# A change to a kernel

A Trainium2 kernel in Tile. Each change is traced through the code before it is run; then its result is given, and at the end why.

## The inputs

From the reference program:

~~~python
D_MODEL = 1024
BATCH = 1
SEQ = 512
DEPTH = 1
GRID_W = 64
EPS = 1e-6
NEG_INF = -1e30
NA_HEADS = 8
NA_HEAD_DIM = 64
NA_WIN_H = 8
NA_WIN_W = 16
NA_QBLOCK_W = 16
NA_BAND_W = NA_QBLOCK_W + NA_WIN_W
NA_WIDTH = NA_HEADS * NA_HEAD_DIM
MLA_HEADS = 8
MLA_QK_NOPE = 64
MLA_QK_ROPE = 32
MLA_V_DIM = 64
MLA_Q_LORA = 256
MLA_KV_LORA = 128
MLA_QBLOCK = 128
MLA_WIDTH = MLA_HEADS * MLA_V_DIM
ROPE_THETA = 10000.0
MIX_WIDTH = NA_WIDTH + MLA_WIDTH
D_IN = 3 * NA_WIDTH + MLA_Q_LORA + MLA_KV_LORA + MLA_QK_ROPE
D_FF = 2816
kernel_name = "hybrid_na_mla_macaron_block"
_drawn_inputs = setup_inputs
def setup_inputs(seed: int = 0) -> dict:
    key = jax.random.key(seed)
    ks = iter(jax.random.split(key, 32))
    def w(shape, fan_in):
        return jax.random.normal(next(ks), shape, jnp.float32) * (fan_in ** -0.5)
    def gain(n):
        return 1.0 + 0.05 * jax.random.normal(next(ks), (DEPTH, n), jnp.float32)
    L = DEPTH
    return {
        "x": jax.random.normal(next(ks), (BATCH, SEQ, D_MODEL), jnp.float32),
        "ffn1_pre_g": gain(D_MODEL),
        "ffn1_w_gu": w((L, D_MODEL, 2 * D_FF), D_MODEL),
        "ffn1_w_down": w((L, D_FF, D_MODEL), D_FF),
        "ffn1_post_g": gain(D_MODEL),
        "mix_pre_g": gain(D_MODEL),
        "w_in": w((L, D_MODEL, D_IN), D_MODEL),
        "na_rpb": 0.1 * jax.random.normal(next(ks), (L, NA_HEADS, 2 * NA_WIN_H - 1, 2 * NA_WIN_W - 1), jnp.float32),
        "mla_q_norm_g": gain(MLA_Q_LORA),
        "mla_w_uq": w((L, MLA_Q_LORA, MLA_HEADS * (MLA_QK_NOPE + MLA_QK_ROPE)), MLA_Q_LORA),
        "mla_kv_norm_g": gain(MLA_KV_LORA),
        "mla_w_ukv": w((L, MLA_KV_LORA, MLA_HEADS * (MLA_QK_NOPE + MLA_V_DIM)), MLA_KV_LORA),
        "na_out_norm_g": gain(NA_WIDTH),
        "mla_out_norm_g": gain(MLA_WIDTH),
        "w_out": w((L, MIX_WIDTH, D_MODEL), MIX_WIDTH),
        "mix_post_g": gain(D_MODEL),
        "ffn2_pre_g": gain(D_MODEL),
        "ffn2_w_gu": w((L, D_MODEL, 2 * D_FF), D_MODEL),
        "ffn2_w_down": w((L, D_FF, D_MODEL), D_FF),
        "ffn2_post_g": gain(D_MODEL),
    }
def setup_inputs(seed=0):
    import zlib
    import numpy as np
    out = dict(_drawn_inputs(seed))
    spreads = {}
    factors = {'ffn2_post_g': 3.595}
    for name, (base, spread) in spreads.items():
        noise = np.random.default_rng([zlib.crc32(name.encode()), seed]).standard_normal(out[name].shape)
        drawn = base * np.exp(spread * noise) if base else spread * noise
        out[name] = __import__('jax').numpy.asarray(drawn.astype(out[name].dtype))
    for name, factor in factors.items():
        out[name] = (out[name] * factor).astype(out[name].dtype)
    return out
~~~

## The kernel

This version passes the check below. Parts that the changes do not touch are left out, as marked.

~~~python
import math
from bisect import bisect_left, bisect_right
from contextlib import ExitStack
from heapq import heapify, heappop, heappush
import numpy as np
import concourse.bass as bass
import concourse.tile as tile
from concourse import mybir
from concourse._compat import with_exitstack
F32 = mybir.dt.float32
F32R = mybir.dt.float32r
AF = mybir.ActivationFunctionType
ALU = mybir.AluOpType
AX = mybir.AxisListType
P = 128
D = 1024
S = 512
NT = S // P
KD = D // P
FF = 2816
NFC = FF // P
GW = 64
GR = 8
EPS = 1e-6
NH = 8
TAIL = 3
class Ring:
    def __init__(self, items):
        self.items = items
        self.i = 0
    def get(self):
        r = self.items[self.i % len(self.items)]
        self.i += 1
        return r
class Plan:
    ahead, margin = 250, 0
    TAIL = {"ACT": 95, "DVE": 75, "POOL": 45, "PE": 176}
    LAG = {"ACT": 60, "DVE": 50, "POOL": 85, "PE": 120, "SP": 60}
    def __init__(self, tc):
        self.tc, self.ops, self.maps, self.lead = tc, [], {}, 0
        nc = tc.nc
        self.engines = {"ACT": nc.scalar, "DVE": nc.vector, "POOL": nc.gpsimd, "PE": nc.tensor, "SP": nc.sync}
    def engine(self, name):
        plan = self
        class Engine:
            def __getattr__(self, op):
                return lambda *a, **k: plan.add(name, op, a, k)
        return Engine()
    @staticmethod
    def runs(x):
        name, ap = x.tensor.name, [list(d) for d in x.ap]
        kind = name.rsplit("_", 1)[0]
        if kind in ("h1", "h2", "gd0", "gd1"):
            n = math.prod(c for _, c in ap)
            return [((kind, 0), [(x.offset, x.offset + n)])]
        if kind not in ("m32", "memr", "psum"):
            return []
        pitch, parts = ap[0]
        p0, o = divmod(x.offset, pitch)
        runs = [(o, o + 1)]
        for step, c in sorted(ap[1:], key=lambda d: abs(d[0])):
            if step == 0 or c == 1:
                continue
            lo, hi = runs[0][0], runs[-1][1]
            if abs(step) <= hi - lo:
                a, b = (0, step * (c - 1))[:: 1 if step > 0 else -1]
                runs = [(lo + a, hi + b)]
            else:
                runs = sorted((a + step * i, b + step * i) for i in range(c) for a, b in runs)
        if kind == "psum":
            return [((kind, 0), sorted({(a // 512 * 512, (b + 511) // 512 * 512) for a, b in runs}))]
        halves = [i for i in range(2) if p0 < 64 * i + 64 and p0 + parts > 64 * i]
        return [((kind, i), runs) for i in halves]
    def touch(self, n, key, lo, hi, write, deps):
        starts, pieces = self.maps.setdefault(key, ([0], [(None, ())]))
        for x in (lo, hi):
            i = bisect_right(starts, x) - 1
# ... lines 78 to 80 left out
        for i in range(bisect_left(starts, lo), bisect_left(starts, hi)):
            w, readers = pieces[i]
            if w is not None and w != n:
                deps.add(w)
            if write:
                deps.update(r for r in readers if r != n)
                pieces[i] = (n, ())
            elif not readers or readers[-1] != n:
                pieces[i] = (w, readers + (n,))
    def add(self, eng, op, a, k):
        is_ap = lambda x: hasattr(x, "ap") and hasattr(x, "offset")
        outs = [x for x in (*a[:1], k.get("out"), k.get("accum_out")) if x is not None and is_ap(x)]
        ins = [x for x in (*a[1:], *(v for n, v in k.items() if n not in ("out", "accum_out"))) if is_ap(x)]
        n, deps = len(self.ops), set()
        for x in ins:
# ... lines 96 to 102 left out
        cols = max(math.prod(c for _, c in list(x.ap)[1:]) for x in outs[:1] + ins)
        kind = lambda x: x.tensor.name.rsplit("_", 1)[0]
        size = math.prod(c for _, c in list(outs[0].ap))
        big = [x for x in ins if math.prod(c for _, c in list(x.ap)[1:]) > 1]
# ... lines 107 to 115 left out
        else:
# ... lines 117 to 121 left out
            fix += 90 * (AF.Exp in a) + 1280 * (cols == 1 and (AF.Exp in a or AF.Silu in a)) + 45 * (op == "scalar_tensor_tensor")
            if k.get("accum_out") is not None:
                fix += 195 if eng == "ACT" else 75
            busy = fix + per * cols - tail
            in_psum = sum(kind(x) == "psum" for x in big + outs)
            lock = in_sb > 1 or in_sb and (eng == "POOL" or not in_psum and eng == "DVE")
        self.ops.append((eng, op, a, k, deps, busy, tail, lock, dma, self.lead))
    def place(self, prio, back):
        ops, n = self.ops, len(self.ops)
        left, after = self.left[back][:], self.after[back]
# ... lines 132 to 137 left out
        for i in range(n):
            if not left[i]:
                heappush(soon[ops[i][0]], (0.0, prio[i], i))
        done = 0
        while done < n:
# ... lines 143 to 157 left out
            if lk:
                s = max(s, lock)
                lock = s + busy
            if e == "PE" and not back:
                if s > idle + 1900:
                    warm = s + 3400
# ... lines 164 to 183 left out
            else:
                end = s + busy + (0 if back else tail)
            start[i] = s if not back else -(end if xfer else s + busy)
            done += 1
            for j in after[i]:
                same = ops[j][0] == e and not xfer
                est[j] = max(est[j], s + busy if same else end + (self.LAG[e] + ops[j][6] if back else self.LAG[ops[j][0]]))
                left[j] -= 1
                if not left[j]:
                    heappush(soon[ops[j][0]], (est[j], prio[j], j))
            self.span = max(free.values())
        return start
    def issue(self, rounds=6):
        n = len(self.ops)
        f = [[] for _ in range(n)]
        b = [list(o[4]) for o in self.ops]
        for j, d in enumerate(b):
            for i in d:
                f[i].append(j)
        self.after = f, b
        self.left = [len(x) for x in b], [len(x) for x in f]
        prio, best = list(range(n)), None
        for r in range(rounds):
            start = self.place(prio, 0)
            if best is None or self.span < best[0]:
                best = self.span, start
            late = self.place([-s for s in start], 1)
            prio = [p - o[9] for p, o in zip(late, self.ops)]
        for i in sorted(range(n), key=lambda i: (best[1][i], i)):
            eng, op, a, k = self.ops[i][:4]
            r = getattr(self.engines[eng], op)(*a, **k)
            self.tc.keep_in_program_order(r)
def r_(ap):
    return ap.bitcast(F32R)
@with_exitstack
def hybrid_block(ctx, tc, A, out):
    nc = tc.nc
    plan = Plan(tc)
    ACT, DVE, POOL, PE, SP = (plan.engine(e) for e in ("ACT", "DVE", "POOL", "PE", "SP"))
    NCOL, N32 = 53184, 14144
    sb = ctx.enter_context(tc.tile_pool(name="sb", bufs=1))
    pp = ctx.enter_context(tc.tile_pool(name="pp", bufs=1, space=bass.MemoryType.PSUM))
    dp = ctx.enter_context(tc.tile_pool(name="dp", bufs=1, space=bass.MemoryType.DRAM))
    m32 = sb.tile([P, N32], F32, name="m32")
    mem = sb.tile([P, NCOL - N32], F32R, name="memr").bitcast(F32)
    at = [0, 0]
    psum = pp.tile([P, 8 * 512], F32, name="psum")
    h1 = dp.tile([S, D], F32, name="h1")
    h2 = dp.tile([S, D], F32, name="h2")
    gd = [dp.tile([NFC * P, S], F32, name=f"gd{i}") for i in range(2)]
    def bank(i, n=512):
        return psum[:, i * 512 : i * 512 + n]
    def new(n):
        at[0] += n
        assert at[0] <= N32
        return m32[:, at[0] - n : at[0]]
    def newr(n):
        at[1] += n
        assert at[1] <= NCOL - N32
        return mem[:, at[1] - n : at[1]]
    ident = new(P)
    tokt = new(NT * 64).rearrange("p (n c) -> p n c", n=NT)
    gout = new(8)
    ones = new(2)
    ors = [new(8) for _ in range(2)]
    nhalf = new(1)
    zero = new(1)
    stat = Ring([new(8) for _ in range(24)])
    raws = Ring([new(1024) for _ in range(3)])
    his = Ring([newr(1024) for _ in range(4)])
    los = Ring([newr(1024) for _ in range(4)])
    big = new(5248)
    gbuf, scr = big[:, :2048], big[:, 2048:]
    def cut(n, k, o=0):
        return Ring([scr[:, o + i * n : o + (i + 1) * n] for i in range(k)])
    tmps = cut(1024, 3)
    sqr = scr[:, 2688:3200]
    bst = Ring([new(8) for _ in range(8)])
    gbs = Ring([gbuf[:, :1024], gbuf[:, 1024:]])
    hall = new(4096)
    h = [hall[:, n * 1024 : (n + 1) * 1024] for n in range(NT)]
    tbl = h[3][:, 512:]
    mask = h[2][:, 512:768]
    tts = [new(1024)]
    R0 = at[1]
    def reg(o, n):
        assert R0 + o + n <= NCOL - N32
        return mem[:, R0 + o : R0 + o + n]
    xb = [0, 4096]
    def xt(k, t0, t1):
        out = []
        for a in range(2):
            o = a * 2048 + k * 256
            if t1 <= 256 or t0 >= 256:
                out.append(reg(xb[t0 // 256] + o + t0 % 256, t1 - t0))
            else:
                v = reg(xb[0] + o, 256)
                out.append(bass.AP(tensor=v.tensor, offset=v.offset, ap=[v.ap[0], [xb[1] - xb[0], 2], [1, 256]]))
        return out
    DVE.memset(nhalf, -0.5)
    DVE.memset(ones, 1.0)
    DVE.memset(zero, 0.0)
    def load_g(name, n=1024):
        t = gbs.get()
        v = A[name]
        SP.dma_start(t[:, :n], bass.AP(tensor=v.tensor, offset=v.offset, ap=[[0, P], [1, n]]))
        return t
    def split(dst_hi, dst_lo, src, eng=DVE):
        ACT.copy(r_(dst_hi), src)
        n = src.shape[-1]
        for c in [slice(i, i + 512) for i in range(0, n, 512)] if eng is POOL else [slice(0, n)]:
            eng.tensor_tensor(r_(dst_lo[..., c]), src[..., c], dst_hi[..., c], ALU.subtract)
    def fetch(src, n=1024):
        raw = raws.get()[:, :n]
        SP.dma_start(raw, src)
        return raw
    def load_w(src, n=1024, eng=DVE, raw=None, to=None):
        raw = fetch(src, n) if raw is None else raw
        hi, lo = to or (his.get()[:, :n], los.get()[:, :n])
        split(hi, lo, raw, eng)
        return hi, lo
    def mm(ps, a, b, start, stop):
        return PE.matmul(ps, r_(a), r_(b), start=start, stop=stop, skip_group_check=True)
    def mm3(ps, a, b, start, stop):
        mm(ps, a[0], b[0], start, False)
        mm(ps, a[0], b[1], False, False)
        mm(ps, a[1], b[0], False, stop)
    def rstd(ms, st=stat):
        r = st.get()[:, 0:1]
        POOL.tensor_tensor(r, ms, nhalf, ALU.pow)
        return r
    def row_rms(src, scratch, scale, eps, st=stat):
        s = st.get()
        ACT.activation(scratch, src, AF.Square, scale=scale, accum_out=s[:, 0:1])
        DVE.tensor_scalar(s[:, 1:2], s[:, 0:1], eps, None, ALU.add)
        return rstd(s[:, 1:2], st)
    def norm(n, g, t=None, sq=None, st=stat):
        t = tmps.get() if t is None else t
        r = row_rms(h[n], t if sq is None else sq, 1.0 / 32, EPS, st)
        DVE.scalar_tensor_tensor(t, h[n], r, g, ALU.mult, ALU.mult)
        return t
    def put_xT(n, t, banks, raw=None):
        for hf in range(2):
            b = bank(banks[hf])
# ... lines 328 to 336 left out
            ]
            split(d[0], d[1], bv)
            if raw is not None:
                ACT.copy(raw[:, hf * 512 : hf * 512 + 512], b)
    def ffn(w_gu, w_dn, gpost, on_tile, L, first, resid, mid_tile=None, rs=None):
        direct, steps = L["direct"], L["steps"]
        gdr = gd[0 if rs is not None else 1].rearrange("(c p) t -> c p t", p=P)
        ws = {}
        def load_gu(c):
            for u in range(2):
                i = 2 * c + u
                hi, lo = load_w(w_gu[i], **L["own"].get(i, {}))
                ws[c, u] = (hi.rearrange("p (k j) -> p k j", k=KD), lo.rearrange("p (k j) -> p k j", k=KD))
        def gate_up(cs, spans, nxt):
            pb = {(c, u): bank((4 + 2 * c + u) % 8) for c in cs for u in range(2)}
            for i, (t0, t1) in enumerate(spans):
                for c in cs:
                    order = [(k, u) for u in range(2) for k in range(KD)]
                    for k, u in sorted(order) if c in by_k else order:
                        wh, wl = ws[c, u]
                        mm3(pb[c, u][:, t0:t1], (wh[:, k, :], wl[:, k, :]), xt(k, t0, t1),
                            k == 0 and i == 0, k == KD - 1 and i == len(spans) - 1)
            nxt()
            for c in cs:
                tm = L["tmp"].get()
                sil, g = tm[:, :512], tm[:, 512:]
                if rs is None:
                    ACT.activation(sil, pb[c, 0], AF.Silu)
                else:
                    DVE.tensor_tensor(sil, pb[c, 0], rs, ALU.mult)
                    ACT.activation(sil, sil, AF.Silu)
                    DVE.tensor_tensor(sil, sil, rs, ALU.mult)
                DVE.tensor_tensor(g, pb[c, 1], sil, ALU.mult)
                SP.dma_start(gdr[c], g)
        sums, sets = L["sums"], L["sets"]
# ... lines 372 to 374 left out
        A_ = {}
        def operands(c):
            m = sets[0 if c == direct else (NFC - 1 - c) % 3]
            sm = sums[L["order"](c)]
            if not raw4:
                o = raws.i % 3
                raw4.append(Ring([raws.items[o], tts[0], raws.items[(o + 1) % 3], raws.items[(o + 2) % 3]]))
            S1, S2, S3, S4 = (sm[:, 512 * i : 512 * i + 512] for i in range(4))
            rg, ru = raw4[0].get(), raw4[0].get()
# ... lines 384 to 399 left out
        def winograd(c):
# ... lines 401 to 403 left out
            B = L["B"]
            def prod(ps, i, b):
                ah, al_ = A_[c][i]
                bh, bl = (v.rearrange("p (k t) -> p k t", k=4) for v in B[b])
                for k in range(4):
                    ks = slice(k * P, k * P + P)
                    mm3(ps, (ah[:, ks], al_[:, ks]), (bh[:, k, :], bl[:, k, :]), k == 0, k == 3)
# ... lines 411 to 420 left out
            G, U = gates.get(), ups.get()
# ... lines 422 to 435 left out
        def after(c):
            if 0 < c < direct - 1:
                load_gu(c + 1)
            for f in steps.get(c, ()):
                f()
            if c == direct - 1:
                operands(direct)
# ... lines 443 to 459 left out
        c0, n_pairs, n_first = L["pairs"]
# ... lines 461 to 468 left out
        def load_gT(c):
            raw = half_g.get()
            SP.dma_start(raw, gdr[c])
            m = slots[c]
            gT[c] = (m[:, :512], m[:, 512:])
            split(m[:, :512], m[:, 512:], raw)
        half_g = Ring([gbuf[:, 1024:1536], gbuf[:, 1536:], tts[0][:, :512], tts[0][:, 512:]])
        def down(c, n, w, first, last, hfs=(0, 1)):
            t = slice(n * P, (n + 1) * P)
            for (a, b) in ((0, 0), (0, 1), (1, 0)):
                for hf in hfs:
                    mm(bank(at[n, hf]), gT[c][a][:, t], w[b][:, hf * 512 : hf * 512 + 512],
                       first and a + b == 0, last and a == 1)
# ... lines 482 to 517 left out
        def down_pairs():
            gs = Ring(range(4))
            W = {i: weight_operands(i, c0 + 2 * i) for i in range(4)}
# ... lines 521 to 525 left out
            def products(n, pairs, fresh):
                for i in pairs:
                    G = gate_operands(gs.get(), c0 + 2 * i, n)
                    for b, l, r in terms[:: -1 if i == n_pairs - 1 else 1]:
                        mm3(bank(b), G[l], W[i][r], b > 3 and fresh and i == 0, i == n_pairs - 1)
                    if n == 2 and 4 + i < n_pairs:
                        W[4 + i] = weight_operands(4 + i, c0 + 8 + 2 * i)
            def join(to, spare, last, back):
                p1, u2, u3 = spare
                ACT.copy(p1, bank(4))
# ... lines 536 to 611 left out
    def wino_steps(x, B, like):
        at = {"11": (0, 0), "21": (1, 0), "22": (1, 1), "T1": (0, 0), "T2": (1, 1), "T3": (0, 1), "T4": (1, 0)}
        def put(name):
            return lambda: split(like(B[name][0]), like(B[name][1]), x(*at[name]))
        def less(eng, a, b, out):
            return lambda: eng.tensor_tensor(x(*out), x(*a), x(*b), ALU.subtract)
        sums = {
            "T1": less(DVE, (0, 1), (0, 0), (0, 0)), "T3": less(DVE, (1, 1), (0, 1), (0, 1)),
            "T2": less(DVE, (1, 1), (0, 0), (1, 1)), "T4": less(DVE, (1, 0), (1, 1), (1, 0)),
        }
        return put, sums
    def tok_rows(v, n):
        return bass.AP(tensor=v.tensor, offset=v.offset + n * 16 * D, ap=[[D, 16], [GW * D, GR], [1, D]])
    def load_bias(i):
        v = A["rpb"]
        for c in range(16):
            src = bass.AP(tensor=v.tensor, offset=v.offset + i * 15 * 256 + 8 + c, ap=[[256, GR], [64, 32], [1, 32]])
            SP.dma_start(tts[i][GR * c : GR * c + GR, :], src)
# ... lines 630 to 635 left out
        PE.matmul(bank(3, P), one, one, start=True, stop=True, skip_group_check=True)
# ... lines 637 to 640 left out
    def two(c, x, k0, k1):
        v, w = x[2 * c], x[2 * c + 1]
        return bass.AP(tensor=v.tensor, offset=v.offset + k0 * P,
                       ap=[v.ap[0], [w.offset - v.offset, 2], [1, (k1 - k0) * P]])
    def load_wx(c, k0, k1, eng=SP):
        eng.dma_start(two(c, wraw, k0, k1), A["ffn1_w_gu"][2 * c : 2 * c + 2].rearrange("u p c -> p u c")[:, :, k0 * P : k1 * P])
    def split_wx(c, k0, k1, eng=ACT):
        hi, lo, src = (two(c, x, k0, k1) for x in (his.items, los.items, wraw))
        if eng is ACT:
            ACT.copy(r_(hi), src)
        else:
            DVE.tensor_copy(r_(hi), src)
        DVE.tensor_tensor(r_(lo), src, hi, ALU.subtract)
    def load_xT(k0, k1):
        SP.dma_start(xall[:, k0:k1, :], A["xT"][k0:k1].rearrange("k p t -> p k t"))
    def split_xT(k):
        hi, lo = (
            bass.AP(tensor=v.tensor, offset=v.offset, ap=[v.ap[0], [xb[1] - xb[0], 2], [1, 256]])
            for v in (reg(xb[0] + a * 2048 + k * 256, 256) for a in range(2))
        )
        src = xraw[k].rearrange("p (a t) -> p a t", a=2)
        ACT.activation(r_(hi), src, AF.Copy, scale=gcol[:, k : k + 1])
        DVE.scalar_tensor_tensor(r_(lo), src, gcol[:, k : k + 1], hi, ALU.mult, ALU.subtract)
# ... lines 664 to 698 left out
    def all_rows(b, v, o):
        parts = reg(o, 512), reg(o + 512, 512)
        split(*parts, v)
        for i in range(2):
            mm(bank(b), oner, parts[i], i == 0, i == 1)
# ... lines 704 to 717 left out
    def load_wv():
        gm.append(load_g("mix_pre_g"))
        for u in range(4):
            o = 18432 + 2048 * u
            wv.append(load_w(A["w_v"][u], to=(reg(o, 1024), reg(o + 1024, 1024))))
    def mix_xT(n):
        put_xT(n, mixt[n], (2 * n, 2 * n + 1))
    def mid1(n):
        if n == 0:
            load_wv()
            load_bias(0)
        if n > 1:
            mix_xT(n - 2)
    def after1(n, t):
        mixt[n] = t
        SP.dma_start(h1[n * P : (n + 1) * P, :], h[n])
        mixt[n] = norm(n, gm[0], mixt[n], psum[:, 2 * n * 512 : (2 * n + 2) * 512])
    def pairs(spots):
        return {k: (reg(a, 1024), reg(b, 1024)) for k, (a, b) in spots.items()}
    his_los = mem[:, :7168]
    B1 = pairs({k: (8192 + 2048 * i, 9216 + 2048 * i) for i, k in enumerate(("11", "21", "22", "T1", "T2", "T3", "T4"))})
    def scale(k):
        return lambda: DVE.scalar_tensor_tensor(xraw[k], xraw[k], gcol[:, k : k + 1], rs, ALU.mult, ALU.mult)
    put, sums = wino_steps(lambda i, j: xall[:, 4 * i : 4 * i + 4, 256 * j : 256 * j + 256], B1,
# ... lines 742 to 757 left out
    def nb():
        return prb.get()
    V = reg(8192, 4096).rearrange("p (n c) -> p n c", n=NT)
    def put_v(V, n, ps):
        v = V[:, n, :]
        f = lambda o, s: bass.AP(tensor=v.tensor, offset=v.offset + o, ap=[v.ap[0], [256, 4], [s, 2], [1, 64]])
        split(f(0, 192), f(64, 64), ps.rearrange("p (j e d) -> p j e d", j=4, e=2))
# ... lines 765 to 767 left out
        ps = bank(2 * n)
# ... lines 769 to 777 left out
    def qk_pair(j):
        m = reg(15360 + 3200 * (j % 2), 3200)
        t4 = [m[:, 1152 + i * 512 : 1664 + i * 512] for i in range(4)]
        qk[j] = [(m[:, 0:576], t4[0], t4[1]), (m[:, 576:1152], t4[2], t4[3])]
        for u in range(2):
            wh, wl = (a.rearrange("p (k c) -> p k c", k=KD) for a in load_w(A["w_qk"][2 * j + u]))
            ps = bank(nb())
            for k in range(KD):
                mm3(ps, (wh[:, k, :], wl[:, k, :]), xt(k, 0, S), k == 0, k == KD - 1)
            for e in range(2):
                q, kh, kl = qk[j][e]
                src = ps[e * 64 : e * 64 + 64, :]
                a, b = e * 64, 64 - e * 64
                if u == 0:
                    ACT.activation(r_(q[a : a + 64, :S]), src, AF.Copy, scale=-0.125)
                    DVE.scalar_tensor_tensor(r_(q[b : b + 64, :S]), src, -0.125, q[a : a + 64, :S], ALU.mult, ALU.subtract)
                    DVE.tensor_copy(r_(q[:, S:]), q[:, 0:64])
                else:
                    ACT.copy(r_(kh[a : a + 64]), src)
                    DVE.tensor_tensor(r_(kl[a : a + 64]), src, kh[a : a + 64], ALU.subtract)
                    ACT.copy(r_(kh[b : b + 64]), src)
                    POOL.tensor_copy(r_(kl[b : b + 64]), kl[a : a + 64])
    oT = {}
    oA = reg(26624, 4096)
    Q_AT = (7168, 5120, 18432, 19456, 20480, 4096, 6144, 25600)
    W_AT = ((12288, 12800, 13312, 13824), (7168, 7680, 21504, 22016), (18432, 18944, 22528, 23040), (23552, 24064, 15872, 17920))
    sqs = [h[0][:, 512:], tts[0][:, :512]]
    def put_o(j, ps, c0=0):
        m = oA[:, j * 1024 : (j + 1) * 1024] if j < 4 else reg(Q_AT[2 * j - 7], 1024)
        oT[j] = (m[:, :512], m[:, 512:])
        g, w = j // 4, ps.shape[-1]
        hi, lo = m[:, c0 : c0 + w], m[:, 512 + c0 : 512 + c0 + w]
        ACT.activation(r_(hi), ps, AF.Copy, scale=gout[:, j : j + 1])
        DVE.scalar_tensor_tensor(r_(lo), ps, gout[:, j : j + 1], hi, ALU.mult, ALU.subtract)
        acc = sqs[g][:, c0 : c0 + w]
        def square(o):
            if g:
                POOL.tensor_tensor(o, ps, ps, ALU.mult)
            else:
                ACT.activation(o, ps, AF.Square)
        if j % 4 == 0:
            square(acc)
            return
        sq = sqr[:, c0 : c0 + w]
        square(sq)
        if j < 7:
            POOL.tensor_tensor(acc, acc, sq, ALU.add)
    def o_rstd(g, ns):
        b = bank(trb.get(), 8)
        w = 2 * len(ns)
        for i, v in enumerate((sqs[g], sqr)[: g + 1]):
            for n, t in enumerate(ns):
                PE.matmul(b[:, 2 * n : 2 * n + 2], v[:, t * P : (t + 1) * P], ones, start=i + n == 0,
                          stop=i == g, skip_group_check=True)
        s = stat.get()[:, :w]
        DVE.tensor_scalar(s, b[:, :w], 1.0 / 512, EPS, ALU.mult, ALU.add)
        r = ors[g][:, 2 * ns[0] : 2 * ns[0] + w]
        POOL.tensor_tensor(r, s, nhalf.to_broadcast([P, w]), ALU.pow)
        return ors[g][:, ::2]
    def by_column(l, k, o, outs):
        DVE.reciprocal(l[:, :k], l[:, :k])
        v = bass.AP(tensor=l.tensor, offset=l.offset, ap=[l.ap[0], [1, k], [0, 64]])
        POOL.tensor_copy(o.rearrange("p (k c) -> p k c", k=k), v)
        for n, out in enumerate(outs):
            PE.transpose(out, o[:, n * P : (n + 1) * P], ident)
    def na_bias(hd):
        tt = tts[hd // 4].rearrange("p (r j c) -> p r j c", r=GR, j=4)[:, :, hd % 4, :]
        tm = tmr.get()
        rev = tt[:, ::-1, ::-1].rearrange("p r c -> p c r")
        f = lambda x: x.rearrange("p (c r) -> p c r", r=GR)
        z = zero.to_broadcast([P, 16, GR])
        POOL.tensor_tensor(f(tm[:, :256]), f(mask), rev, ALU.subtract)
        for p, o in ((slice(0, 64), 0), (slice(64, P), 16)):
            POOL.tensor_tensor(f(tm[p, 256:]), z[p], rev[p, o : o + 16, :], ALU.subtract)
        return tm
    tmr = Ring([gbuf[:, 384 * i : 384 * i + 384] for i in range(3)])
    tms = {}
    def na_pair(j):
# ... lines 856 to 859 left out
        for e in range(2):
            hd = 2 * j + e
            for x in (hd, hd + 1):
                if x < NH and x not in tms:
                    tms[x] = na_bias(x)
            tm = tms[hd]
            q, kh, kl = heads[e]
            pt = pts.get()
            ph, pl = pt[:, :896], pt[:, 896:]
            for n in range(NT):
# ... lines 870 to 873 left out
                if n < 3:
                    for i, k in enumerate((kh, kl)):
                        mm(ps, qn, k[:, n * P : n * P + 256], i == 0, i == 1)
                    sc = half.get()
                    DVE.tensor_tensor_reduce(out=sc, in0=ps, in1=tm[:, :256], scale=1.0, scalar=3.0e38,
                                             op0=ALU.add, op1=ALU.min, accum_out=mn)
                else:
                    for i, k in enumerate((kh, kl)):
                        k = k.rearrange("p (m t) -> p m t", m=NT)[:, 0:NT:3, :]
                        mm(ps.rearrange("p (m t) -> p m t", m=2), qn, k, i == 0, i == 1)
                    sc = half.get()[:, :P]
                    for p, o in ((slice(0, 64), P), (slice(64, P), 0)):
                        DVE.tensor_tensor_reduce(out=sc[p], in0=ps[p, o : o + P], in1=tm[p, 256:], scale=1.0,
                                                 scalar=3.0e38, op0=ALU.add, op1=ALU.min, accum_out=mn[p])
                ACT.activation(sc, sc, AF.Exp, bias=mn, scale=-1.0, accum_out=l[:, 2 * n + e : 2 * n + e + 1])
                L = sc.shape[-1]
                bt = bank(trb.get(), L)
# ... lines 891 to 893 left out
                if n < 3:
                    split(ph[:, c : c + 256], pl[:, c : c + 256], bt)
                else:
                    f = lambda x: bass.AP(tensor=x.tensor, offset=x.offset + 832, ap=[x.ap[0], [-832, 2], [1, 64]])
                    split(f(ph), f(pl), bt.rearrange("p (m t) -> p m t", m=2))
            if e:
                o, r = gbuf[:, 1152:1664], bank(trb.get())
                v = r[:, 448:]
                v = bass.AP(tensor=v.tensor, offset=v.offset, ap=[v.ap[0], [-448, 2], [1, 64]])
                by_column(l, 8, o, [r[:, 64 + n * P : 192 + n * P] for n in range(3)] + [v])
                ACT.copy(o, r)
            for m in range(NT):
                c0, c1 = max(256 * m - 64, 0), min(256 * m + 192, 896)
                t0 = max(P * m - 64, 0)
                v = V[:, m, hd * P : (hd + 1) * P]
                for i, pr in enumerate((ph, pl)):
                    mm(po[e][:, t0 : t0 + c1 - c0], v, pr[:, c0:c1], m + i == 0, m == NT - 1 and i == 1)
            a, b = e * 64, 64 - e * 64
            ACT.copy(ov[a : a + 64], po[e][b : b + 64])
            DVE.tensor_tensor(ov[a : a + 64], po[e][a : a + 64], ov[a : a + 64], ALU.add)
        DVE.tensor_tensor(o, ov, o, ALU.mult)
        put_o(j, o)
    pts = Ring([reg(21760, 1792), reg(23552, 1792)])
    qk_pair(0)
    for hd in range(2):
        tms[hd] = na_bias(hd)
    load_bias(1)
    na_pair(0)
    qk_pair(1)
    na_pair(1)
    qk_pair(2)
    na_pair(2)
    qk_pair(3)
    SP.dma_start(tbl, A["tbl"])
    SP.dma_start(tokt.rearrange("p n c -> p (n c)"), A["tokt"])
    na_pair(3)
    rA = o_rstd(0, range(NT))
    gc = (gbuf[:, 1792:], h[2][:, 768:896])
    v = A["g_c"]
    for t, o in zip(gc, (0, 256)):
        SP.dma_start(t, bass.AP(tensor=v.tensor, offset=v.offset + o, ap=[[0, P], [1, t.shape[-1]]]))
    cb = [t[:, :512] for t in h]
    wc = [load_w(A["w_c"][u], 832) for u in range(4)]
    prep = Ring(list(range(6)))
    cT = reg(14336, 4096).rearrange("p (a b t) -> p a b t", a=2, b=4)
    cTh = [cT[:, 0, i, :] for i in range(4)]
    cTl = [cT[:, 1, i, :] for i in range(4)]
    def latent(n):
        ps = bank(nb(), 416)
        for k in range(KD):
            w = [a.rearrange("p (k c) -> p k c", k=2)[:, k % 2, :] for a in wc[k // 2]]
            mm3(ps, xt(k, n * P, (n + 1) * P), w, k == 0, k == KD - 1)
        s = stat.get()
        ACT.activation(cb[n][:, :256], ps[:, :256], AF.Square, scale=1.0 / 16, accum_out=s[:, 0:1])
        ACT.activation(cb[n][:, 256:384], ps[:, 256:384], AF.Square, scale=128.0 ** -0.5, accum_out=s[:, 1:2])
        DVE.tensor_scalar(s[:, 2:4], s[:, 0:2], EPS, None, ALU.add)
        r = stat.get()
        POOL.tensor_tensor(r[:, 0:2], s[:, 2:4], nhalf.to_broadcast([P, 2]), ALU.pow)
        r1, r2 = r[:, 0:1], r[:, 1:2]
        c = cb[n]
        DVE.scalar_tensor_tensor(c[:, 0:256], ps[:, 0:256], r1, gc[0], ALU.mult, ALU.mult)
        DVE.scalar_tensor_tensor(c[:, 256:384], ps[:, 256:384], r2, gc[1], ALU.mult, ALU.mult)
        tk = tokt[:, n, :]
        DVE.tensor_tensor(c[:, 384:416], ps[:, 384:416], tk[:, 0:32], ALU.mult)
        v = ps[:, 400:416]
        v = bass.AP(tensor=v.tensor, offset=v.offset, ap=[v.ap[0], [-16, 2], [1, 16]])
        DVE.tensor_tensor(c[:, 416:448].rearrange("p (a c) -> p a c", a=2), v,
                          tk[:, 32:64].rearrange("p (a c) -> p a c", a=2), ALU.mult)
        v = [bass.AP(tensor=x.tensor, offset=x.offset, ap=[x.ap[0], [0, 2], [1, 32]])
             for x in (c[:, 384:416], c[:, 416:448])]
        DVE.tensor_tensor(c[:, 448:512].rearrange("p (a c) -> p a c", a=2), v[0], v[1], ALU.add)
    def latent_T(n):
        b = bank(prep.get())
        for i in range(4):
            PE.transpose(b[:, i * P : (i + 1) * P], cb[n][:, i * P : (i + 1) * P], ident)
        t = slice(n * P, (n + 1) * P)
        split(cT[:, 0, :, t], cT[:, 1, :, t], b.rearrange("p (b t) -> p b t", b=4))
    for n in range(NT):
        latent(n)
    for n in range(NT):
        latent_T(n)
    raw = raws.get()
    for u in range(2):
        SP.dma_start(raw[:, 512 * u : 512 * u + 512].rearrange("p (h c) -> p h c", h=NH),
                          A["w_ukv"].rearrange("p (h u c) -> p h u c", u=2, h=NH)[:, :, u])
    w = load_w(None, raw=raw, to=(reg(12288, 1024), reg(13312, 1024)))
    wk, wv = ([x[:, o : o + 512] for x in w] for o in (0, 512))
    V2 = reg(0, 4096).rearrange("p (n c) -> p n c", n=NT)
    def latent_v(n):
        ps = bank(prep.get())
        t = slice(n * P, (n + 1) * P)
        mm3(ps, (cTh[2][:, t], cTl[2][:, t]), wv, True, True)
        put_v(V2, n, ps)
    for n in range(NT):
        latent_v(n)
    Q = {}
    wq = {}
    def q_weights(u):
        raw = raws.get()
        to, src = raw.rearrange("p (i c) -> p i c", i=8), A["w_uq"][u].rearrange("p (i c) -> p i c", i=8)
        for o, c0, c1 in ((0, 0, 96), (96, 80, 96), (112, 64, 80)):
            SP.dma_start(to[:, :, o : o + c1 - c0], src[:, :, c0:c1])
        wq[u] = [x.rearrange("p (k h c) -> p k h c", k=2, h=4) for x in load_w(None, raw=raw)]
    def q_head(hd):
        hi, lo = wq[hd // 4]
        i = hd % 4
        ps = bank(prep.get())
        for k in range(2):
            mm3(ps, (hi[:, k, i, :], lo[:, k, i, :]), (cTh[k], cTl[k]), k == 0, k == 1)
        q = reg(Q_AT[hd], 1024)
        Q[hd] = (q[:, :512], q[:, 512:])
        DVE.tensor_tensor(ps, ps, tbl, ALU.mult)
        split(q[:, :512], q[:, 512:], ps)
    q_weights(0)
    q_weights(1)
    for hd in range(NH):
        q_head(hd)
    kbuf = [(cTh[3], cTl[3])]
    for o in range(4):
        m = reg(21504 + 1024 * o, 1024)
        kbuf.append((m[:, :512], m[:, 512:]))
    kbuf += [(cTh[i], cTl[i]) for i in (0, 1, 2)]
    def rope_rows(hd):
        k = cT[64:128, :, 3, :]
        d = kbuf[hd][0][64:128, :]
        step = kbuf[hd][1].offset - kbuf[hd][0].offset
        o = r_(bass.AP(tensor=d.tensor, offset=d.offset, ap=[d.ap[0], [step, 2], [1, 512]]))
        POOL.dma_start(o, r_(k))
    def k_pair(j):
        ps = bank(prep.get())
        w = [a[:, j * P : (j + 1) * P] for a in wk]
        mm3(ps, w, (cTh[2], cTl[2]), True, True)
        for e in range(2):
            hd = 2 * j + e
            kh, kl = kbuf[hd]
            split(kh[0:64], kl[0:64], ps[e * 64 : e * 64 + 64, :])
    def mla_pair(j, hf):
        po = bank(pob.get())
        c0 = hf * 256
        o = osr.get()
        l = stat.get()
        for e in range(2):
            hd = 2 * j + e
            kt = kbuf[hd]
            qh, ql = Q[hd]
            pt = pts.get()
            ph, pl = (pt[:, a * 1024 : (a + 1) * 1024].rearrange("p (m t) -> p m t", m=NT) for a in range(2))
            for n in (2 * hf, 2 * hf + 1):
                t = slice(n * P, (n + 1) * P)
                ps = bank(scb.get())
                mm3(ps, (qh[:, t], ql[:, t]), kt, True, True)
                s = stat.get()
                DVE.tensor_reduce(s[:, 0:1], ps, AX.X, ALU.min)
                sc = half.get()
                i = 2 * (n % 2) + e
                ACT.activation(sc, ps, AF.Exp, bias=s[:, 0:1], scale=-1.0, accum_out=l[:, i : i + 1])
                bt = bank(trb.get())
                for m in range(NT):
                    PE.transpose(bt[:, m * P : (m + 1) * P], sc[:, m * P : (m + 1) * P], ident)
                t = slice(n % 2 * P, (n % 2 + 1) * P)
                split(ph[:, :, t], pl[:, :, t], bt.rearrange("p (m t) -> p m t", m=NT))
            pe = po[:, e * 256 : (e + 1) * 256]
            for m in range(NT):
                v = V2[:, m, hd * P : (hd + 1) * P]
                mm(pe, v, ph[:, m, :], e == 0 and m == 0, False)
                mm(pe, v, pl[:, m, :], False, m == NT - 1)
            a, b = e * 64, 64 - e * 64
            ACT.copy(o[a : a + 64], pe[b : b + 64])
            DVE.tensor_tensor(o[a : a + 64], pe[a : a + 64], o[a : a + 64], ALU.add)
        r = rowb.get()
        by_column(l, 4, tts[0][:, 512:768], [r[:, :P], r[:, P:]])
        DVE.tensor_tensor(o, r, o, ALU.mult)
        put_o(4 + j, o, c0)
    scb, trb, pob, prb = Ring((0, 1)), Ring((2, 3)), Ring((4,)), Ring((5, 6))
    rowb = Ring([bank(7)[:, :256], bank(7)[:, 256:]])
    pts = Ring([reg(8192, 2048), reg(10240, 2048)])
    half, osr = cut(512, 4), cut(256, 2, 2048)
    def w_out_a(n, hf):
        t, c = slice(n * P, (n + 1) * P), slice(hf * 512, hf * 512 + 512)
        ps = bank(nb())
        for j in range(4):
            oh, ol = oT[j]
            mm3(ps, (oh[:, t], ol[:, t]), (wa[j][0][:, c], wa[j][1][:, c]), j == 0, j == 3)
        ACT.activation(h[n][:, c], ps, AF.Copy, scale=rA[:, n : n + 1])
    def w_b(j):
        to = [reg(o, 512) for o in W_AT[j]]
        step = [b - a for a, b in zip(W_AT[j][::2], W_AT[j][1::2])]
        raw = fetch(A["w_out"][4 + j]).rearrange("p (a c) -> p a c", a=2)
        hi, lo = (bass.AP(tensor=x.tensor, offset=x.offset, ap=[x.ap[0], [d, 2], [1, 512]])
                  for x, d in zip(to[::2], step))
        split(hi, lo, raw, POOL)
        return to[:2], to[2:]
    def w_out_b(n, b0, hr, mg=None):
        t = slice(n * P, (n + 1) * P)
        mx = h[n]
        SP.dma_start(hr, h1[n * P : (n + 1) * P, :])
        ps = psum[:, b0 * 512 : b0 * 512 + 1024]
        for j in range(4):
            oh, ol = oT[4 + j]
            for hf in range(2):
                c = slice(hf * 512, hf * 512 + 512)
                mm3(ps[:, c], (oh[:, t], ol[:, t]), (wb[j][0][hf], wb[j][1][hf]), j == 0, j == 3)
        DVE.scalar_tensor_tensor(mx, ps, rB[:, n : n + 1], mx, ALU.mult, ALU.add)
        mg = mx if mg is None else mg
        if mg is not mx:
            DVE.tensor_tensor(mg, mx, gp, ALU.mult)
        sq = reg(14336, 1)
        sq = r_(bass.AP(tensor=sq.tensor, offset=sq.offset, ap=[sq.ap[0], [2048, 2], [1, 512]]))
        r = row_rms(mx.rearrange("p (a c) -> p a c", a=2), sq, 1.0 / 32, EPS, bst)
        if mg is mx:
            DVE.tensor_tensor(mg, mx, gp, ALU.mult)
        DVE.scalar_tensor_tensor(mx, mg, r, hr, ALU.mult, ALU.add)
        SP.dma_start(h2[n * P : (n + 1) * P, :], mx)
        r = row_rms(mx.rearrange("p (a c) -> p a c", a=2), sq, 1.0 / 32, EPS, bst)
        DVE.scalar_tensor_tensor(hr, mx, r, gn, ALU.mult, ALU.mult)
        put_xT(n, hr, (2, 3), mx)
    for hd in range(1, NH - 1):
        rope_rows(hd)
    for j in range(4):
        k_pair(j)
    rope_rows(NH - 1)
    wa = [load_w(A["w_out"][j], eng=POOL) for j in range(4)]
    gp, gn = load_g("mix_post_g"), load_g("ffn2_pre_g")
    wb = [w_b(0)]
    parts = [(n, hf) for n in (2, 3, 0, 1) for hf in range(2)]
    for i, (j, hf) in enumerate(((0, 1), (0, 0), (1, 1), (1, 0), (2, 1), (3, 1))):
        mla_pair(j, hf)
        for _ in range((2, 1, 1, 1, 2, 1)[i]):
            w_out_a(*parts.pop(0))
        if i == 1:
            wb.append(w_b(1))
        if i == 3:
            wb += [w_b(2), w_b(3)]
    rB = o_rstd(1, (2, 3))
    xb[1] = 26624
    mla_pair(2, 0)
    w_out_b(2, 5, raws.get())
    mla_pair(3, 0)
    w_out_b(3, 5, raws.get())
    ACT.activation(scr[:, 0:1], half.items[3][:, 0:1], AF.Silu)
    o_rstd(1, (0, 1))
    w_out_b(0, 5, tmps.get(), tmps.items[2])
    w_out_b(1, 0, tmps.get(), tmps.items[2])
    def after2(n, t):
        for hf in range(2):
            c = slice(hf * 512, hf * 512 + 512)
            SP.dma_start(tok_rows(out, n)[:, :, c], h[n][:, c])
    B2 = pairs({"11": (xb[0], xb[0] + 2048), "21": (xb[0] + 1024, xb[0] + 3072), "22": (xb[1] + 1024, xb[1] + 3072)}
               | {k: (4096 + 2048 * i, 5120 + 2048 * i) for i, k in enumerate(("T1", "T2", "T3", "T4"))})
    h4 = hall.rearrange("p (n k t) -> p n k t", n=NT, k=KD)
    put, sums = wino_steps(lambda i, j: h4[:, 2 * j : 2 * j + 2, 4 * i : 4 * i + 4, :], B2,
                           lambda v: v.rearrange("p (k n t) -> p n k t", k=4, n=2))
    steps2 = {1: [sums["T1"], sums["T3"], sums["T2"], put("T1"), sums["T4"]], 2: [put("T2"), put("T3"), put("T4")]}
    L2 = {
        "tmp": cut(1024, 3), "sums": (hall[:, :2048], gbuf),
        "sets": (reg(12288, 7168), reg(19456, 7168), his_los), "B": B2, "steps": steps2, "direct": 3,
        "own": {4: {"to": (reg(20480, 1024), reg(24576, 1024)), "eng": POOL}},
        "order": lambda c: c % 2,
        "pairs": (3, 8, 4), "w_at": (19456, 0, 7168, -8192),
        "g_at": ((14336, 15360), (16384, 17408), (26624, 27648), (28672, 29696)),
        "slots": (18432, 25600, 0, 1024), "w_last": 19456,
    }
    ffn(A["ffn2_w_gu"], A["ffn2_w_down"], "ffn2_post_g", after2, L2, (256, 0), lambda n: h2[n * P : (n + 1) * P, :])
    plan.issue()
def _tables():
    c = np.arange(S) // GR
    r = np.arange(S) % GR
    inv = (1.0 / (np.float32(10000.0) ** (np.arange(8, dtype=np.float32) / np.float32(8)))).astype(np.float32)
    ang = np.concatenate([r[:, None].astype(np.float32) * inv, c[:, None].astype(np.float32) * inv], -1)
    cos = np.cos(ang.astype(np.float64))
    sin = np.sin(ang.astype(np.float64))
    scale = -(96.0 ** -0.5)
    tbl = np.empty((P, S), np.float64)
    tbl[:64] = scale
    tbl[64:80] = tbl[80:96] = scale * cos.T
    tbl[96:112] = -scale * sin.T
    tbl[112:128] = scale * sin.T
    tok = np.concatenate([cos, cos, -sin, sin], -1).reshape(NT, P, 64).transpose(1, 0, 2)
    ci = np.arange(P) // GR
    kc = np.arange(32)
    bad = (kc[None] < ci[:, None]) | (kc[None] >= ci[:, None] + 16)
    m = np.repeat(np.where(bad, 1e30, 0.0), GR, axis=1)
    f = lambda a: np.ascontiguousarray(a, dtype=np.float32)
    return {"ident": f(np.eye(P)), "tbl": f(tbl), "tokt": f(tok.reshape(P, NT * 64)), "mask": f(m)}
def _layout(inputs):
    a = {k: np.asarray(v) for k, v in inputs.items()}
    x = a["x"].reshape(GR, GW, KD, P)
    d = {"x": a["x"].reshape(S, D), "xT": x.transpose(2, 3, 1, 0).reshape(KD, P, S)}
# ... lines 1182 to 1192 left out
    d["w_c"] = w[:, :, 1536:].reshape(4, 2, P, 416).transpose(0, 2, 1, 3).reshape(4, P, 832)
    rp = np.zeros((NH, 15, 64), np.float32)
    rp[:, :, 16:47] = a["na_rpb"][0][:, ::-1, ::-1]
    d["rpb"] = rp.reshape(2, 4, 15, 64).transpose(0, 2, 1, 3)
    d["g_c"] = np.concatenate([a["mla_q_norm_g"], a["mla_kv_norm_g"]], -1).reshape(1, 384)
    d["w_uq"] = a["mla_w_uq"].reshape(2, P, 2, 384).transpose(2, 1, 0, 3).reshape(2, P, 768)
    d["w_ukv"] = a["mla_w_ukv"].reshape(P, 1024)
    d["g_o"] = np.concatenate([a["na_out_norm_g"], a["mla_out_norm_g"]], -1).reshape(8, P).T
    d["w_out"] = a["w_out"].reshape(8, P, 1024)
    d.update(_tables())
    return {k: np.ascontiguousarray(v) for k, v in d.items()}
def kernel(**inputs):
    import concourse.bacc as bacc
# ... lines 1206 to 1208 left out
    for name, a in _layout(inputs).items():
        arrays["in_" + name] = a
        aps[name] = nc.dram_tensor("in_" + name, a.shape, mybir.dt.from_np(a.dtype), kind="ExternalInput").ap()
    out = nc.dram_tensor("out_0", (S, D), F32, kind="ExternalOutput").ap()
# ... lines 1213 to 1217 left out
~~~

## The check

Each version is built for the chip and then run in the instruction-level simulator with its race detector on. The run must end, and the outputs must be finite and agree with the reference within bounds. A version can fail by a data race, a semaphore race, a deadlock, NaN or inf, wrong values, a read of memory that it has not written, or a refusal by the build. The simulator fills memory that was never written with NaN and refuses most reads of bytes that still belong to an earlier tile. Tile gives a tile its slot at its first write; tiles of one tag take their slots in the order in which the code first writes them, while other ready work may be reordered; a deadlock over slots is found when the kernel is built.

## Change 1, to the kernel above

~~~diff
--- before.py
+++ after.py
@@ -24,6 +24,7 @@
 EPS = 1e-6
 NH = 8
 TAIL = 3
+Q_SCALE = -(96.0 ** -0.5)
 class Ring:
     def __init__(self, items):
         self.items = items
@@ -262,7 +263,7 @@
     gbs = Ring([gbuf[:, :1024], gbuf[:, 1024:]])
     hall = new(4096)
     h = [hall[:, n * 1024 : (n + 1) * 1024] for n in range(NT)]
-    tbl = h[3][:, 512:]
+    cos4, sin4 = h[3][:, 512:], h[1][:, 512:]
     mask = h[2][:, 512:768]
     tts = [new(1024)]
     R0 = at[1]
@@ -924,9 +925,13 @@
     qk_pair(2)
     na_pair(2)
     qk_pair(3)
-    SP.dma_start(tbl, A["tbl"])
+    v = A["tbl"]
+    SP.dma_start(cos4, bass.AP(tensor=v.tensor, offset=v.offset + 64 * S, ap=[[0, 4], [S, 32], [1, S]]))
     SP.dma_start(tokt.rearrange("p n c -> p (n c)"), A["tokt"])
     na_pair(3)
+    for i in range(8):
+        o = (112, 96)[i % 2] * S
+        SP.dma_start(sin4[16 * i : 16 * i + 16], bass.AP(tensor=v.tensor, offset=v.offset + o, ap=[[S, 16], [1, S]]))
     rA = o_rstd(0, range(NT))
     gc = (gbuf[:, 1792:], h[2][:, 768:896])
     v = A["g_c"]
@@ -959,9 +964,10 @@
         v = bass.AP(tensor=v.tensor, offset=v.offset, ap=[v.ap[0], [-16, 2], [1, 16]])
         DVE.tensor_tensor(c[:, 416:448].rearrange("p (a c) -> p a c", a=2), v,
                           tk[:, 32:64].rearrange("p (a c) -> p a c", a=2), ALU.mult)
-        v = [bass.AP(tensor=x.tensor, offset=x.offset, ap=[x.ap[0], [0, 2], [1, 32]])
-             for x in (c[:, 384:416], c[:, 416:448])]
-        DVE.tensor_tensor(c[:, 448:512].rearrange("p (a c) -> p a c", a=2), v[0], v[1], ALU.add)
+        DVE.tensor_tensor(c[:, 448:480], c[:, 384:416], c[:, 416:448], ALU.add)
+        v = c[:, 496:512]
+        v = bass.AP(tensor=v.tensor, offset=v.offset, ap=[v.ap[0], [-16, 2], [1, 16]])
+        DVE.tensor_copy(v, c[:, 448:480].rearrange("p (a c) -> p a c", a=2))
     def latent_T(n):
         b = bank(prep.get())
         for i in range(4):
@@ -990,24 +996,39 @@
     wq = {}
     def q_weights(u):
         raw = raws.get()
-        to, src = raw.rearrange("p (i c) -> p i c", i=8), A["w_uq"][u].rearrange("p (i c) -> p i c", i=8)
-        for o, c0, c1 in ((0, 0, 96), (96, 80, 96), (112, 64, 80)):
-            SP.dma_start(to[:, :, o : o + c1 - c0], src[:, :, c0:c1])
-        wq[u] = [x.rearrange("p (k h c) -> p k h c", k=2, h=4) for x in load_w(None, raw=raw)]
-    def q_head(hd):
-        hi, lo = wq[hd // 4]
-        i = hd % 4
-        ps = bank(prep.get())
-        for k in range(2):
-            mm3(ps, (hi[:, k, i, :], lo[:, k, i, :]), (cTh[k], cTl[k]), k == 0, k == 1)
-        q = reg(Q_AT[hd], 1024)
-        Q[hd] = (q[:, :512], q[:, 512:])
-        DVE.tensor_tensor(ps, ps, tbl, ALU.mult)
-        split(q[:, :512], q[:, 512:], ps)
+        src = A["w_uq"][u].rearrange("p (i c) -> p i c", i=8)
+        for o, c0, c1 in ((0, 0, 64), (512, 64, 96)):
+            SP.dma_start(raw[:, o : o + 8 * (c1 - c0)].rearrange("p (i c) -> p i c", i=8), src[:, :, c0:c1])
+        wq[u] = load_w(None, 768, raw=raw[:, :768])
+    def q_heads(u):
+        for i in range(4):
+            q = reg(Q_AT[4 * u + i], 1024)
+            Q[4 * u + i] = (q[:, :512], q[:, 512:])
+        def product(o, step):
+            ps = bank(prep.get())
+            for k in range(2):
+                mm3(ps, [x[:, o + step * k : o + step * k + P] for x in wq[u]], (cTh[k], cTl[k]), k == 0, k == 1)
+            return ps
+        ps, p2 = product(512, P), bank(prep.get())
+        DVE.tensor_tensor(p2, ps, sin4, ALU.mult)
+        DVE.tensor_tensor(ps, ps, cos4, ALU.mult)
+        for a, x in enumerate((ps, p2)):
+            m = reg(8192 + 2048 * u + 1024 * a, 1024)
+            split(m[:, :512], m[:, 512:], x)
+            for i in range(4):
+                q = reg(Q_AT[4 * u + i], 1024)
+                SP.dma_start(q[64 + 32 * a : 96 + 32 * a], m[32 * i : 32 * i + 32])
+        for j in range(2):
+            ps = product(P * j, 256)
+            for e in range(2):
+                hi, lo = (x[0:64] for x in Q[4 * u + 2 * j + e])
+                x = ps[64 * e : 64 * e + 64]
+                ACT.activation(r_(hi), x, AF.Copy, scale=Q_SCALE)
+                DVE.scalar_tensor_tensor(r_(lo), x, Q_SCALE, hi, ALU.mult, ALU.subtract)
     q_weights(0)
     q_weights(1)
-    for hd in range(NH):
-        q_head(hd)
+    for u in range(2):
+        q_heads(u)
     kbuf = [(cTh[3], cTl[3])]
     for o in range(4):
         m = reg(21504 + 1024 * o, 1024)
@@ -1083,7 +1104,7 @@
                   for x, d in zip(to[::2], step))
         split(hi, lo, raw, POOL)
         return to[:2], to[2:]
-    def w_out_b(n, b0, hr, mg=None):
+    def w_out_b(n, b0, hr):
         t = slice(n * P, (n + 1) * P)
         mx = h[n]
         SP.dma_start(hr, h1[n * P : (n + 1) * P, :])
@@ -1094,15 +1115,11 @@
                 c = slice(hf * 512, hf * 512 + 512)
                 mm3(ps[:, c], (oh[:, t], ol[:, t]), (wb[j][0][hf], wb[j][1][hf]), j == 0, j == 3)
         DVE.scalar_tensor_tensor(mx, ps, rB[:, n : n + 1], mx, ALU.mult, ALU.add)
-        mg = mx if mg is None else mg
-        if mg is not mx:
-            DVE.tensor_tensor(mg, mx, gp, ALU.mult)
         sq = reg(14336, 1)
         sq = r_(bass.AP(tensor=sq.tensor, offset=sq.offset, ap=[sq.ap[0], [2048, 2], [1, 512]]))
         r = row_rms(mx.rearrange("p (a c) -> p a c", a=2), sq, 1.0 / 32, EPS, bst)
-        if mg is mx:
-            DVE.tensor_tensor(mg, mx, gp, ALU.mult)
-        DVE.scalar_tensor_tensor(mx, mg, r, hr, ALU.mult, ALU.add)
+        DVE.tensor_tensor(mx, mx, gp, ALU.mult)
+        DVE.scalar_tensor_tensor(mx, mx, r, hr, ALU.mult, ALU.add)
         SP.dma_start(h2[n * P : (n + 1) * P, :], mx)
         r = row_rms(mx.rearrange("p (a c) -> p a c", a=2), sq, 1.0 / 32, EPS, bst)
         DVE.scalar_tensor_tensor(hr, mx, r, gn, ALU.mult, ALU.mult)
@@ -1132,8 +1149,8 @@
     w_out_b(3, 5, raws.get())
     ACT.activation(scr[:, 0:1], half.items[3][:, 0:1], AF.Silu)
     o_rstd(1, (0, 1))
-    w_out_b(0, 5, tmps.get(), tmps.items[2])
-    w_out_b(1, 0, tmps.get(), tmps.items[2])
+    w_out_b(0, 5, tmps.get())
+    w_out_b(1, 0, tmps.get())
     def after2(n, t):
         for hf in range(2):
             c = slice(hf * 512, hf * 512 + 512)
~~~

### Trace

1. The hunks, in order.
 - `Q_SCALE = -(96.0 ** -0.5)` is a new Python constant.
 - `tbl` at `h[3][:, 512:]` becomes `cos4`; `sin4` is new at `h[1][:, 512:]`.
 - The one table load becomes one load into `cos4` and, after `na_pair(3)`, eight 16-row loads into `sin4`.
 - `latent`: columns 448 to 511 of `cb[n]` are written by an add and a reversed copy.
 - `q_weights` lays a 768-column raw; `q_head` becomes `q_heads`, with staging at `reg(8192 + 2048*u + 1024*a, 1024)`, SP DMAs into Q rows 64 to 127, and direct writes of rows 0 to 63.
 - `w_out_b` loses `mg`; its last two calls lose the third buffer.

2. `cos4`. The source is `offset=v.offset + 64 * S, ap=[[0, 4], [S, 32], [1, S]]`: table rows 64 to 95, four times, 128 rows of 512. Rows 64:80 and 80:96 both hold `scale * cos.T`. Is [4,32,512] against [128,512] a shape refusal? `after2` already pairs a [16,8,512] DRAM pattern with `h[n][:, c]` of [128,512], so this form builds. A source may repeat.

3. `sin4`. Trip i=0 loads table rows 112:128 (+scale·sin) into rows 0:16; i=1 loads rows 96:112 (−scale·sin) into 16:32; i=7 loads rows 96:112 into 112:128. `v` is still `A["tbl"]`, since `na_pair` binds its own. Could `h[1][:, 512:]` still be live? `after1` stores `h[n]` to `h1`; `cb` uses only `[:, :512]`. Where `tts[1]` lives is left out, but its readers end in `na_pair(3)`, traced before these loads, and `m32` is tracked by `runs`. The next writer there is `w_out_a(1, 1)`, traced after the last `q_heads`. The order is recorded as WAR and RAW edges.

4. K's rotated columns. The add puts rot[0:32] at 448:480. The copy's destination starts at 496 with `[-16, 2], [1, 16]`, so 496:512 takes rot[0:16] and 480:496 takes rot[16:32]. `runs` gives (480, 512) within `c`: `abs(step)` is 16, the run length is 16, and the pair is (-16, 0). Source and destination are disjoint; all 64 columns are written before `latent_T` reads them. Negative output steps already occur in the `-832` split.

5. Q's rotation against this K. Per head, staged `ps` holds x·scale·cos and goes to Q rows 64:96. Staged `p2` holds x1·scale·sin in its first 16 rows and −x2·scale·sin in the next 16, going to rows 96:128. K rows 96:112 are rot[16:32] and 112:128 are rot[0:16]. The sum is (x1cos − x2sin)·rot[0:16] + (x2cos + x1sin)·rot[16:32], the same rotation as before. The order is swapped consistently.

6. Weights. `i` is k·4+h. Raw 0:512 holds eight 64-column nope blocks, 512:768 eight 32-column rope blocks. `product(512, P)` reads 512:640 and 640:768, the rope of four heads for k=0 and 1. `product(P*j, 256)` at j=1 reads 128:256 and 384:512, heads 2 and 3. All lie below 768, and `load_w(None, 768, raw=raw[:, :768])` writes just those.

7. PSUM. Per `u`, `prep` gives four successive banks of six, so `ps` and `p2` differ. `DVE.tensor_tensor(p2, ps, sin4, ALU.mult)` has one PSUM input and an fp32 PSUM output, which the Trainium skill's PSUM page permits. It precedes the in-place cosine multiply in the recorded order. `p2` is fully written before its split.

8. Staging. Addresses are 8192, 9216, 10240, 11264, ending at 12288. `V` there was last read in `na_pair(3)`; `wk`/`wv` weights start at 12288; `V2` ends at 4096; the new `pts` at 8192 and 10240 are used later. `memr` is tracked by halves, and each 32-row slice falls in one half. No unordered reuse appears. Q rows 0:64, 64:96 and 96:128 cover all 128 before `mla_pair` reads them.

9. Nope rows. `ACT.activation(r_(hi), x, AF.Copy, scale=Q_SCALE)` moves partitions 64:128 to 0:64, as `k_pair` does. The DVE op has one PSUM and one SBUF input, so the two-SBUF-input quadrant hang does not apply.

10. Dtypes of the new Q writers. `SP.dma_start(q[64 + 32 * a : 96 + 32 * a], m[32 * i : 32 * i + 32])` moves plain F32 views on both sides. The destination is in `memr`, allocated as `F32R`, and is read by `mm(r_(a), r_(b))`. Do other printed writers into that tensor use F32? `split`, `put_o`, `qk_pair` and `split_wx` all write `r_(...)`. `w_out_b` writes even its dead Square scratch at 14336 as `r_`. Raw F32 loads go to `raws`, in `m32`. The one printed DMA into `memr`, `rope_rows`, is `POOL.dma_start(o, r_(k))` with `o` also `r_`.

11. Why that form matters. The Trainium skill's DMA page says a float32r destination always counts as a cast, and only the GpSimd queue casts. `rope_rows` thus pays for the software queue to have its bytes typed float32r. The new copy, of identical kind, is an uncast F32 write. The bits are right, since `split` rounded them in staging, so no numeric fault arises. The open matter is a builder rule that producers of float32r matmul operands write float32r. The skill does not state it; the two-tensor layout, the `r_` on dead scratch and the POOL DMA are printed evidence for it.

12. `w_out_b`. Without `mg`, `mx` is multiplied by `gp` after `row_rms` has read it, the branch tiles 2 and 3 already took. Then `mx*r + hr` is formed in place elementwise. `tmps.get()` still supplies distinct `hr` buffers. The values stand.

13. Weighing. Rotation, weights, banks, staging and liveness all close. The one exposed access is the F32 SP DMA into Q rows that float32r matmuls consume, breaking a discipline kept by every printed writer of `memr`. If the builder holds that rule, it is met at build, before any run. Evidence for it is indirect, so a pass remains quite possible; the forecast leans to a refusal.

Verdict before the run: the build refuses it (chance of passing: 44 in 100).

### Result

The version passed the check. It also gave the right result on a Trainium2 chip.

## Why change 1 passed

A near version was refused by the build:

~~~text
ValueError: only gpsimd can initiate dmas that cast (dtypes that differ, or float32r to float32r), but attempted to cast in_=AP(tensor=Tile(name='memr_64', shape=VecI64([128, 39040]), dtype=dt.float32r, base_partition=0, manual_sbuf_range=None, manual_base_name=None, donated_from=None), offset=16384, ap=[[39040, 32], [1, 1024]], const_val=None, runtime_checks=(), dep_tracking_offset=None) to out=AP(tensor=Tile(name='memr_64', shape=VecI64([128, 39040]), dtype=dt.float32r, base_partition=0, manual_sbuf_range=None, manual_base_name=None, donated_from=None), offset=2513920, ap=[[39040, 32], [1, 1024]], const_val=None, runtime_checks=(), dep_tracking_offset=None)
[cut]
~~~

From that version to this one (the hunks that bear on the fault; 4 others are left out):

~~~diff
--- before.py
+++ after.py
@@ -1018,5 +1018,5 @@
             for i in range(4):
                 q = reg(Q_AT[4 * u + i], 1024)
-                SP.dma_start(r_(q[64 + 32 * a : 96 + 32 * a]), r_(m[32 * i : 32 * i + 32]))
+                SP.dma_start(q[64 + 32 * a : 96 + 32 * a], m[32 * i : 32 * i + 32])
         for j in range(2):
             ps = product(P * j, 256)
~~~

The riskiest new access is the copy of staged Q rows into the matmul operands, `SP.dma_start(q[64 + 32 * a : 96 + 32 * a], m[32 * i : 32 * i + 32])`. Both sides are slices of `reg(...)`, so they are views of `mem`, which is `sb.tile([P, NCOL - N32], F32R, name="memr").bitcast(F32)`: F32 to F32, no cast, legal on the SP queue. The bytes were already written through `r_(...)` by `split(m[:, :512], m[:, 512:], x)`, so a bit copy is numerically right.

The near version wrote `SP.dma_start(r_(q[...]), r_(m[...]))`. Its message gives the rule: only gpsimd may start a DMA that casts, "or float32r to float32r". The printed access fits: 32 partitions, pitch 39040, 1024 columns; out offset 2513920 is 64·39040 + 15360, row 64. The DMA skill page likewise ties float32r destinations to GpSimd. That no builder check demands float32r from this DMA is shown by the accepted build.

Elsewhere, the swapped order of K's rotated halves matches table rows 112 then 96 in `sin4`, and the staging at 8192 to 12287 lies between `V`'s last use and the later `pts`.

The trace in hindsight. Step 11 went wrong, and step 13 rested on it. It read `POOL.dma_start(o, r_(k))` and the `r_` on dead scratch as evidence that every producer of `memr` must write float32r, then forecast a refusal. Step 11 itself held the fact that separates this version from the near one: a float32r destination counts as a cast, reserved to GpSimd. The changed line's views carry no `r_`, so by that rule the SP copy is no cast, as step 11 itself said, and no other rule against it was in evidence; the printed `.bitcast(F32)` on `memr` shows the type.

Step 6's "just those" holds: 512 + 256 = 768. In step 8 the clause that `V` was last read in `na_pair(3)` holds. Step 12 rightly notes that tiles 2 and 3 already took the in-place branch. No second fault was named.

To carry over. When a change adds a DMA between float32r buffers, check the dtype of the views it is given and the queue that issues it: plain F32 views of bytes already rounded may go on SP, float32r views only on GpSimd.
